# A change to a kernel

A Trainium2 kernel in raw Bass. Each change is traced through the code before it is run; then its result is given, and at the end why.

## The inputs

From the reference program:

~~~python
D_MODEL = 1024
BATCH = 1
SEQ = 256
DEPTH = 1
NORM_EPS = 1e-5
GLA_HEADS = 4
GLA_DK = 128
GLA_DV = 256
GLA_GATE_RANK = 16
GLA_TAU = 16.0
GLA_CHUNK = 64
SWA_Q_HEADS = 16
SWA_KV_HEADS = 2
SWA_GROUP = SWA_Q_HEADS // SWA_KV_HEADS
SWA_HEAD_DIM = 64
SWA_WINDOW = 128
ROPE_THETA = 10000.0
N_EXPERTS = 32
TOP_K = 4
D_FF = D_MODEL
SWIGLU_LIMIT = 7.0
SWIGLU_ALPHA = 1.702
MOE_BLOCK = 256
SPLIT_SIZES = (
    GLA_HEADS * GLA_DK,
    GLA_HEADS * GLA_DK,
    GLA_HEADS * GLA_DV,
    GLA_HEADS * GLA_DV,
    GLA_GATE_RANK,
    SWA_Q_HEADS * SWA_HEAD_DIM,
    SWA_KV_HEADS * SWA_HEAD_DIM,
    SWA_KV_HEADS * SWA_HEAD_DIM,
    D_MODEL,
    D_MODEL,
)
D_IN = sum(SPLIT_SIZES)
kernel_name = "hybrid_gla_swa_sink_moe"
_drawn_inputs = setup_inputs
def setup_inputs(seed: int = 0) -> dict:
    key = jax.random.key(seed)
    ks = jax.random.split(key, 20)
    f32 = jnp.float32
    L = DEPTH
    def nrm(k, shape, scale):
        return jax.random.normal(k, shape, f32) * scale
    return {
        "x": nrm(ks[0], (BATCH, SEQ, D_MODEL), 1.0),
        "g_mix": 1.0 + nrm(ks[1], (L, D_MODEL), 0.02),
        "w_in": nrm(ks[2], (L, D_MODEL, D_IN), D_MODEL ** -0.5),
        "b_in": nrm(ks[3], (L, D_IN), 0.02),
        "w_gla_gate": nrm(ks[4], (L, GLA_GATE_RANK, GLA_HEADS * GLA_DK), GLA_GATE_RANK ** -0.5),
        "b_gla_gate": nrm(ks[5], (L, GLA_HEADS * GLA_DK), 0.5),
        "g_gla_head": 1.0 + nrm(ks[6], (L, GLA_DV), 0.02),
        "w_gla_out": nrm(ks[7], (L, GLA_HEADS * GLA_DV, D_MODEL), (GLA_HEADS * GLA_DV) ** -0.5),
        "sinks": nrm(ks[8], (L, SWA_Q_HEADS), 1.0),
        "w_swa_out": nrm(ks[9], (L, SWA_Q_HEADS * SWA_HEAD_DIM, D_MODEL), (SWA_Q_HEADS * SWA_HEAD_DIM) ** -0.5),
        "w_out": nrm(ks[10], (L, D_MODEL, D_MODEL), D_MODEL ** -0.5),
        "g_ffn": 1.0 + nrm(ks[11], (L, D_MODEL), 0.02),
        "w_router": nrm(ks[12], (L, D_MODEL, N_EXPERTS), D_MODEL ** -0.5),
        "b_router": nrm(ks[13], (L, N_EXPERTS), 0.01),
        "w_e1": nrm(ks[14], (L, N_EXPERTS, D_MODEL, 2 * D_FF), D_MODEL ** -0.5),
        "b_e1": nrm(ks[15], (L, N_EXPERTS, 2 * D_FF), 0.01),
        "w_e2": nrm(ks[16], (L, N_EXPERTS, D_FF, D_MODEL), D_FF ** -0.5),
        "b_e2": nrm(ks[17], (L, N_EXPERTS, D_MODEL), 0.01),
        "g_final": 1.0 + nrm(ks[18], (D_MODEL,), 0.02),
    }
def setup_inputs(seed=0):
    import zlib
    import numpy as np
    out = dict(_drawn_inputs(seed))
    spreads = {}
    factors = {'g_gla_head': 3.36, 'sinks': 3.502, 'b_e1': 8.0, 'b_e2': 8.0, 'g_final': 2.907}
    for name, (base, spread) in spreads.items():
        noise = np.random.default_rng([zlib.crc32(name.encode()), seed]).standard_normal(out[name].shape)
        drawn = base * np.exp(spread * noise) if base else spread * noise
        out[name] = __import__('jax').numpy.asarray(drawn.astype(out[name].dtype))
    for name, factor in factors.items():
        out[name] = (out[name] * factor).astype(out[name].dtype)
    return out
~~~

## The kernel

This version passes the check below. Parts that the changes do not touch are left out, as marked.

~~~python
from contextlib import ExitStack
import numpy as np
import concourse.bass as bass
from concourse import mybir
ALU = mybir.AluOpType
ACT = mybir.ActivationFunctionType
F32 = mybir.dt.float32
F32R = mybir.dt.float32r
BF16 = mybir.dt.bfloat16
U32 = mybir.dt.uint32
I32 = mybir.dt.int32
AX_X = mybir.AxisListType.X
P = 128
D = 1024
SEQ = 256
TT = SEQ // P
KT = D // P
# ... lines 18 to 30 left out
NE = 32
TOPK = 4
SLOTS = 64
PASSES = SEQ // SLOTS
# ... lines 35 to 37 left out
BW = 512
# ... lines 39 to 43 left out
HTL_SLOT = 0
CH1, CH2 = 8, 4
CH = CH1 + CH2
# ... lines 47 to 55 left out
TOKEN_MAJOR = {"sq0", "sq1", "skv", "gv0", "gv1", "gr0", "gr1", "wo0", "wo1"}
BIAS_ROWS = ["sq0", "sq1", "skv", "gv0", "gv1", "gr0", "gr1"]
NPJ = 3
C_GMIX, C_BQ, C_BK, C_BGA, C_BGB, C_BGATE, C_GFFN, C_BLR = 0, 8, 12, 16, 24, 32, 36, 44
NCV = 45
# ... lines 61 to 73 stand in the diff
def tables():
    t = np.zeros((P, NTAB), np.float32)
    p = np.arange(P)[:, None]
    t[:, T_ID:T_ID + P] = np.eye(P)
    s = np.arange(SEQ)[None, :]
    t[:, T_SWA:T_SWA + SEQ] = np.where((s > p) & (s <= p + P), 0.0, NEG)
# ... lines 80 to 92 left out
def program(nc, x, wblk, wskv, wgate, cv, rows, brow, tab, wrout, be1, be2, gfin, wexp, out):
    with ExitStack() as ctx:
        def sb(name, shape, dt=F32):
            return ctx.enter_context(nc.sbuf_tensor(name, shape, dt))
        def sem(name):
            return ctx.enter_context(nc.semaphore(name))
        shapes = {"HT": [P, KT, SEQ], "GV": [P, TT, D], "GR": [P, TT, D], "SQ": [P, TT, D], "SQR": [P, TT, D]}
        with ExitStack() as rounded:
            slots_R = [rounded.enter_context(nc.sbuf_tensor(f"slot{n}_R", [P, SLOTW], F32R)) for n in range(NSLOT)]
            HT_R, GV_R, GR_R, SQ_R, SQR_R = [
                rounded.enter_context(nc.sbuf_tensor(name + "_R", shape, F32R)) for name, shape in shapes.items()]
        ring = sb("ring", [P, NSLOT * SLOTW])
        HT = sb("HT", shapes["HT"])
        GV = sb("GV", shapes["GV"])
# ... lines 107 to 109 left out
        X = sb("X", [P, TT, D])
        SIG = sb("SIG", [P, D])
# ... lines 112 to 115 left out
        BRW = sb("BRW", [P, 2, BW])
        CV = sb("CV", [P, NCV])
        ROW = sb("ROW", [P, NROW])
        TAB = sb("TAB", [P, NTAB])
# ... lines 120 to 133 left out
        ident = TAB[:, T_ID:T_ID + P]
# ... lines 135 to 163 left out
        HTL, HTL_R = (slot(HTL_SLOT, r).rearrange("p (k t) -> p k t", k=KT) for r in (False, True))
        qT = feature(SQ)
        HT2 = (HT_R[:], HTL_R)
# ... lines 167 to 173 left out
        RK = GRf[:, 0:TT * 129].rearrange("p (i e) -> p i e", i=TT)
# ... lines 175 to 178 left out
        BIG = GRf[:, 712:712 + TT * NE].rearrange("p (i e) -> p i e", i=TT)
# ... lines 180 to 183 left out
        BE2 = BRW[0:3 * NE, :, SEQ:2 * SEQ].bitcast(BF16)
        SQRf = SQR[:].rearrange("p i d -> p (i d)")
        SQf = SQ[:].rearrange("p i d -> p (i d)")
        XP = [a.bitcast(BF16).rearrange("p (i d) -> p i d", i=TT)
              for a in (SQRf[:, 0:D], SQRf[:, D:2 * D], GRf[:, D:2 * D])]
        REST = SQf.rearrange("p (i d) -> p i d", i=TT)
# ... lines 190 to 193 left out
        Y = PTf[:, 512:1024]
        SELG = PTf[:, 1024:1280].rearrange("p (i r c) -> p i r c", i=TT, r=2)
        SEL = PTf[:, 1280:1344].bitcast(BF16).rearrange("p (i c) -> p i c", i=TT)
        SELE = PTf[0:3 * NE, 1344:1376].bitcast(BF16)
# ... lines 198 to 201 left out
        SELT = BRW
        OUTB = GV
        PS = ctx.enter_context(nc.psum_tensor("PS", [P, 8, 512], F32))
        def bk(b, w=512, p=P):
            return PS[0:p, b, 0:w]
        x_in, ident_in, tab_in, cv_in, row_in = sem("x_in"), sem("ident_in"), sem("tab_in"), sem("cv_in"), sem("row_in")
        wg_in, wr_in, be1_in, be2_in, gfin_in = sem("wg_in"), sem("wr_in"), sem("be1_in"), sem("be2_in"), sem("gfin_in")
        unit_in = [sem(f"unit_in{q}") for q in range(len(W_SLOTS))]
        hi_ready = sem("hi_ready")
        lo_v, lo_p = sem("lo_v"), sem("lo_p")
        first_used = sem("first_used")
        bias_in = [sem(f"bias_in{q}") for q in range(2)]
        pj_full = [sem(f"pj_full{b}") for b in range(NPJ)]
        pj_free = [sem(f"pj_free{b}") for b in range(NPJ)]
        ssq0, var0, sd0 = sem("ssq0"), sem("var0"), sem("sd0")
        diag_ready, rsr_full, xt_full, ht_raw, ht_hi, ht_ready = (
            sem("diag_ready"), sem("rsr_full"), sem("xt_full"), sem("ht_raw"), sem("ht_hi"), sem("ht_ready"))
        lr_full, lr_ready, z_full, z_ready = sem("lr_full"), sem("lr_ready"), sem("z_full"), sem("z_ready")
        qrot_ready, qt_full, qt_ready = sem("qrot_ready"), sem("qt_full"), sem("qt_ready")
        krot_ready, kt_full, kt_ready = sem("krot_ready"), sem("kt_full"), sem("kt_ready")
        gate_neg, gate_sp, decay_in, decay_out = sem("gate_neg"), sem("gate_sp"), sem("decay_in"), sem("decay_out")
        gla_ops, gla_sc, gla_pt, gla_o, gla_sq, gla_var, gla_sd, gla_oa = (
            sem("gla_ops"), sem("gla_sc"), sem("gla_pt"), sem("gla_o"), sem("gla_sq"), sem("gla_var"), sem("gla_sd"), sem("gla_oa"))
        gla_zero = sem("gla_zero")
        gr_sig, gr_ready = sem("gr_sig"), sem("gr_ready")
        oat_full, oat_hi, oat_lo = sem("oat_full"), sem("oat_hi"), sem("oat_lo")
# ... lines 228 to 233 stand in the diff
        mix_ready, mix_hi, mix_lo = sem("mix_ready"), sem("mix_hi"), sem("mix_lo")
        ssq1, var1, sd1, xn_ready, xnT_full, xnT_ready, lg_full = (
            sem("ssq1"), sem("var1"), sem("sd1"), sem("xn_ready"), sem("xnT_full"), sem("xnT_ready"), sem("lg_full"))
        top_ready, eg_ready, mask_ready, rank_full, gat_ready, gatT_full, gatT_ready, np_ready = (
            sem("top_ready"), sem("eg_ready"), sem("mask_ready"), sem("rank_full"), sem("gat_ready"), sem("gatT_full"), sem("gatT_ready"), sem("np_ready"))
        slot_in = [sem(f"slot_in{s}") for s in range(NSLOT)]
        chunk_used = sem("chunk_used")
        sel_ready, xg_full, xt_ready = sem("sel_ready"), sem("xg_full"), sem("xt_ready")
        u_read, glu_ready, sgm_ready, act_ready = sem("u_read"), sem("glu_ready"), sem("sgm_ready"), sem("act_ready")
        y_ready, at_full, at_ready = sem("y_ready"), sem("at_full"), sem("at_ready")
        selg_ready, selT_full, selT_a, selT_b = sem("selg_ready"), sem("selT_full"), sem("selT_a"), sem("selT_b")
        sele_ready, xp1, rest1, xp2, xp3, be1_ready = (
            sem("sele_ready"), sem("xp1"), sem("rest1"), sem("xp2"), sem("xp3"), sem("be1_ready"))
        moe_done, xf_ready, ssqf, varf, sdf, out_ready, out_done = (
            sem("moe_done"), sem("xf_ready"), sem("ssqf"), sem("varf"), sem("sdf"), sem("out_ready"), sem("out_done"))
        qt_cp, selg_raw, lin_ready = sem("qt_cp"), sem("selg_raw"), sem("lin_ready")
        dve_step, act_step = sem("dve_step"), sem("act_step")
# ... lines 251 to 253 left out
        def w_unit(u, rounded=False):
            return slot(W_SLOTS[w_slot(u)], rounded)[:, 0:unit_width(u)]
        def h_unit(u, rounded=False):
            return slot(H_SLOTS[(u - (NU - len(H_SLOTS))) % len(H_SLOTS)], rounded)[:, 0:unit_width(u)]
        def unit_width(u):
            return KH * (SKVW if BLOCKS[u // 2] == "skv" else BW)
        def by_pool(u):
# ... lines 261 to 267 stand in the diff
        def slot_of(c):
            s = (RING0 + c) % NSLOT
            return s, ring[:, s * SLOTW:(s + 1) * SLOTW]
        def multiplied(eng, u):
            if u % 2 == 0:
                eng.wait_ge(first_used, u // 2 + 1)
            elif BLOCKS[u // 2] == "skv":
                eng.wait_ge(lr_full, 1)
            else:
                eng.wait_ge(pj_full[u % NPJ], u // NPJ + 1)
        def evacuated(eng, u):
            eng.wait_ge(pj_free[u % NPJ], u // NPJ + 1)
# ... lines 280 to 286 stand in the diff
                s, dst = slot_of(c)
                if c == 0:
                    sp.wait_ge(gla_o, GH)
                    sp.wait_ge(sw_out, NGRP)
                if RING0 + c >= NSLOT and c < NSLOT:
                    if s == HTL_SLOT:
                        multiplied(sp, GATES_DONE - 1)
                    elif s in W_SLOTS:
                        multiplied(sp, NU - len(W_SLOTS) + W_SLOTS.index(s))
                    else:
                        multiplied(sp, NU - len(H_SLOTS) + H_SLOTS.index(s))
                if c >= NSLOT:
                    sp.wait_ge(chunk_used, c - NSLOT + 1)
                sp.dma_start(dst, wexp[c]).then_inc(slot_in[s], 16)
            early = 0
            for u in range(NU):
                if u >= len(W_SLOTS):
                    multiplied(sp, u - len(W_SLOTS))
                if BLOCKS[u // 2] == "skv":
                    sp.dma_start(w_unit(u), wskv[u % 2]).then_inc(unit_in[w_slot(u)], 16)
# ... lines 307 to 313 stand in the diff
                    last = BLOCKS.index(BIAS_ROWS[n - 2])
                    if u == 2 * last + 7:
                        evacuated(sp, 2 * last)
                        evacuated(sp, 2 * last + 1)
                        bias(n)
# ... lines 319 to 322 left out
            def load_body(turn, e0):
                for c in range(UNROLL * CH):
                    s, dst = slot_of(c)
                    sp.wait_ge(chunk_used, turn * (UNROLL * CH) + c - NSLOT + 1)
                    sp.dma_start(dst, wexp[e0 * CH + c]).then_inc(slot_in[s], 16)
# ... lines 328 to 331 left out
            sp.wait_ge(np_ready, 1)
            passes = sp.value_load(NBI[0:1, 0:1], min_val=1, max_val=PASSES)
            with sp.If(passes > 1):
                with sp.Fori(1, passes) as b:
                    with sp.Fori(0, NE // UNROLL) as i:
                        load_body(b * (NE // UNROLL) + i, i * UNROLL)
            for i in range(TT):
                sp.wait_ge(out_ready, i + 1)
                sp.dma_start(out[i * P:(i + 1) * P, BW:D], OUTB[:, i, BW:D]).then_inc(out_done, 16)
            sp.wait_ge(out_done, 2 * 16 * TT)
# ... lines 342 to 351 stand in the diff
            def gr_finish(u):
                n, m = (u - 14) // 2, u % 2
                part = GR[:, m, n * BW:(n + 1) * BW]
                pool.wait_ge(gr_sig, u - 13)
                nc.gpsimd.tensor_tensor(part, part, SIG[:, m * BW:(m + 1) * BW], ALU.mult).then_inc(gr_half, 1)
                pool.wait_ge(gr_half, u - 13)
                pv = part.rearrange("p (h d) -> p h d", h=2)
                nc.gpsimd.tensor_tensor(pv, pv, ROW[:, R_HEAD:R_HEAD + GDV].unsqueeze(1).broadcast_to([P, 2, GDV]),
                                        ALU.mult).then_inc(gr_ready, 1)
            for u in range(NU):
                if by_pool(u):
                    pool.wait_ge(hi_ready, u + 1)
                    nc.gpsimd.tensor_tensor(w_unit(u, True), w_unit(u), h_unit(u, True).bitcast(F32),
                                            ALU.subtract).then_inc(lo_p, 1)
# ... lines 366 to 377 left out
            pool.dma_start(SIG[:], gfin.partition_broadcast(P)).then_inc(gfin_in, 16)
            pool.wait_ge(xp1, 1)
            nc.gpsimd.tensor_tensor(REST[:, 1, :], xn[:, 1, :], XP[0][:, 1, :], ALU.subtract).then_inc(rp1, 1)
            pool.wait_ge(xp2, 1)
            nc.gpsimd.tensor_tensor(XP[2][:, 1, :], REST[:, 1, :], XP[1][:, 1, :], ALU.subtract).then_inc(rp2, 1)
        @block.tensor
# ... lines 384 to 396 stand in the diff
                          start=True, stop=True)
            last.then_inc(rsr_full, 1)
            usage = [0]
            def pj_bank():
# ... lines 401 to 405 left out
            def dense(i, hooks={}):
                name = BLOCKS[i]
                token = name in TOKEN_MAJOR
                src = {"gl": OA2, "sw": OB2, "wo": MIX2}.get(name[:2], HT2)
                w = KVW if name == "skv" else BW
                width = SKVW if name == "skv" else BW
                banks = []
                for kh in range(2):
                    u = 2 * i + kh
                    split_done(pe, u)
                    ws = (h_unit(u, True), w_unit(u, True))
# ... lines 417 to 423 stand in the diff
                                last = mm(dst, left(k, a), right(k, b), start=(kh == 0 and k == 0 and a + b == 0 and first),
                                          stop=(kh == 1 and k == KH - 1 and b == 1), skip_group_check=True)
                        return last
                    for half in range(2):
                        if kh == 0:
                            banks.append(pj_bank())
                        b = banks[half]
                        first = True
                        if token:
                            last = chain(bk(b, w), lambda k, p: src[p][:, KH * kh + k, half * P:(half + 1) * P],
# ... lines 434 to 444 left out
                        if half == 1 and name == "skv":
# ... lines 446 to 448 left out
                            last.then_inc(lr_full if kh else first_used, 1)
# ... lines 450 to 584 left out
            def logits(n):
                for k in range(KH * n, KH * (n + 1)):
                    if k % 2 == 0:
                        pe.wait_ge(xnT_ready, k // 2 + 1)
                    for i in range(TT):
                        last = mm(PS[:, 3 - i, 0:NE], xnT[:, k, i * P:(i + 1) * P], WR[:, k, :],
                                  start=(k == 0), stop=(k == KT - 1))
                return last
            pe.wait_ge(wr_in, 16)
# ... lines 594 to 599 stand in the diff
            mm(PS[:, 4, NE:2 * NE], tri, MK[:, 1, :], start=True, stop=False)
# ... lines 601 to 611 stand in the diff
                        last = mm(PS[:, 7, k * SLOTS:(k + 1) * SLOTS], XP[n // TT][:, n % TT, k * P:(k + 1) * P],
                                  SEL[:, n % TT, :], start=(n == 0), stop=(n == 3 * TT - 1))
                last.then_inc(xg_full, 1)
            def scatter(tiles=range(TT)):
                for i in tiles:
                    for n in range(2):
                        last = mm(bk(2 * i + n), SELT[:, n, i * P:(i + 1) * P], Y,
                                  start=False, stop=True, skip_group_check=True)
# ... lines 620 to 625 left out
            pe.wait_ge(xp3, 1)
# ... lines 627 to 633 left out
            with pe.Fori(0, passes) as b:
                with pe.Fori(0, NE // UNROLL) as it:
                    turn = b * (NE // UNROLL) + it
                    for j in range(UNROLL):
                        e = turn * UNROLL + j
                        def chunk(c):
                            s, data = slot_of(j * CH + c)
                            pe.wait_ge(slot_in[s], turn * 48 + 16 * ((j * CH + c) // NSLOT + 1))
                            return data
                        pe.wait_ge(sele_ready, e + 1)
                        pe.wait_ge(selT_a, e + 1)
# ... lines 645 to 658 stand in the diff
                        pe.wait_ge(sel_ready, e + 2)
                        gather()
                        pe.wait_ge(selg_ready, e + 1)
                        pe.wait_ge(u_read, e + 1)
                        for i in range(TT):
                            last = nc.tensor.transpose(PS[:, 5, i * P:(i + 1) * P], SELG[:, i], ident)
                        last.then_inc(selT_full, 1)
                        pe.wait_ge(act_ready, e + 2)
                        for q in range(4):
                            last = nc.tensor.transpose(PS[:, 4, q * P:(q + 1) * P], LIN[:, q * P:(q + 1) * P], ident)
                        last.then_inc(at_full, 1)
                        pe.wait_ge(at_ready, e + 1)
                        for c in range(CH2):
# ... lines 672 to 677 left out
                            last.then_inc(chunk_used, 1)
            total = passes * NE
            pe.wait_ge(y_ready, total + 1)
            pe.wait_ge(selT_a, total + 1)
            pe.wait_ge(selT_b, total + 1)
            for i in range(TT):
                scatter([i]).then_inc(moe_done, 1)
        @block.scalar
        def _(act):
            fn = nc.scalar.activation
            steps = [0]
            def link(ins):
                steps[0] += 1
                ins.then_inc(act_step, 1)
                act.wait_ge(act_step, steps[0])
            def split(u):
                landed(act, u)
# ... lines 695 to 701 stand in the diff
                steps[0] += 1
                act.wait_ge(act_step, steps[0])
# ... lines 704 to 710 stand in the diff
            split(0)
            for a in range(4):
                act.wait_ge(ht_raw, 2 * (a + 1))
                fn(HT_R[:, 2 * a:2 * a + 2, :], HTL[:, 2 * a:2 * a + 2, :], ACT.Copy).then_inc(ht_hi, 1)
                if a == 1:
# ... lines 716 to 720 left out
            fn(LRT[0:RANK, :], PS[0:RANK, 3, 0:SEQ], ACT.Identity, bias=col(C_BLR, p=RANK)).then_inc(lr_ready, 1)
# ... lines 722 to 737 left out
            fn(W1, W1, ACT.Ln, bias=1.0).then_inc(gate_sp, 1)
# ... lines 739 to 742 left out
            for a in range(2):
                act.wait_ge(qt_full, a + 1)
                fn(qT[:, 2 * a:2 * a + 2, :], PS[:, 4 + a, :].rearrange("p (k t) -> p k t", k=2), ACT.Copy).then_inc(qt_cp, 1)
            split(13)
            def swa_exp(n):
# ... lines 748 to 753 left out
                fn(S_ES[q], S_DS[q], ACT.Exp).then_inc(sw_exp, 1)
# ... lines 755 to 759 left out
            def gr_sigmoid(u):
# ... lines 761 to 764 left out
                fn(SIG[:, m * BW:(m + 1) * BW], GR[:, m, n * BW:(n + 1) * BW], ACT.Sigmoid).then_inc(gr_sig, 1)
            def decays():
# ... lines 767 to 770 left out
                fn(v0[:, :, P:SEQ], b0[:, :, P:SEQ], ACT.Exp, scale=1.0 / TAU).then_inc(decay_out, 1)
                for n, w in ((2, W1), (3, W2)):
                    act.wait_ge(decay_in, n)
                    fn(w, w, ACT.Exp, scale=1.0 / TAU).then_inc(decay_out, 1)
                act.wait_ge(decay_in, 4)
                act.wait_ge(decay_out, 1)
                fn(B, TMP, ACT.Exp, scale=1.0 / TAU).then_inc(decay_out, 1)
                act.wait_ge(decay_out, 4)
                fn(TMP, TMP, ACT.Exp, scale=-1.0 / TAU).then_inc(decay_out, 1)
# ... lines 780 to 789 left out
            def high_t(dst, full, done):
                for a in range(4):
                    act.wait_ge(full, a + 1)
                    fn(dst[:, 2 * a:2 * a + 2, :], PS[:, 4 + a, :].rearrange("p (k t) -> p k t", k=2), ACT.Copy).then_inc(done, 1)
# ... lines 794 to 807 left out
            fn(S_GSD, S_GVAR, ACT.Sqrt).then_inc(gla_sd, 1)
# ... lines 809 to 816 left out
            for c in range(2):
                act.wait_ge(mix_ready, c + 1)
                fn(MIX2[0][:, 2 * c:2 * c + 2, :].rearrange("p k t -> p (k t)"), MIX[c], ACT.Copy).then_inc(mix_hi, 1)
            split(NU - 3)
            split(NU - 2)
            for c in range(2, 4):
                act.wait_ge(mix_ready, c + 1)
                fn(MIX2[0][:, 2 * c:2 * c + 2, :].rearrange("p k t -> p (k t)"), MIX[c], ACT.Copy).then_inc(mix_hi, 1)
# ... lines 825 to 832 left out
            fn(S_SD, S_VAR, ACT.Sqrt).then_inc(sd1, 1)
            for n, i in enumerate((1, 0)):
                act.wait_ge(xn_ready, n + 1)
                fn(XP[0][:, i, :], xn[:, i, :], ACT.Copy).then_inc(xp1, 1)
            act.wait_ge(rp1, 1)
            fn(XP[1][:, 1, :], REST[:, 1, :], ACT.Copy).then_inc(xp2, 1)
            act.wait_ge(rest1, 1)
            fn(XP[1][:, 0, :], REST[:, 0, :], ACT.Copy).then_inc(xp2, 1)
            for i in range(TT):
                act.wait_ge(top_ready, i + 1)
                fn(S_EG[i], S_V8[i][:, 0:TOPK], ACT.Exp, bias=S_NV[i], accum_out=S_ES4[i]).then_inc(eg_ready, 1)
            act.wait_ge(np_ready, 1)
            passes = act.value_load(NBI[0:1, 0:1], min_val=1, max_val=PASSES)
            with act.Fori(0, passes) as b:
                with act.Fori(0, NE) as e:
                    done = b * NE + e
                    act.wait_ge(glu_ready, done + 1)
                    fn(SGM, GLU, ACT.Sigmoid, scale=ALPHA).then_inc(sgm_ready, 1)
                    act.wait_ge(selT_full, done + 1)
                    fn(SELT[0:SLOTS, 0, 0:SEQ], PS[0:SLOTS, 5, 0:SEQ], ACT.Copy).then_inc(selT_a, 1)
                    act.wait_ge(at_full, done + 1)
                    fn(AT, bk(4), ACT.Copy).then_inc(at_ready, 1)
                    act.wait_ge(chunk_used, done * CH + CH)
# ... lines 856 to 864 stand in the diff
                act.wait_ge(rsf, i + 1)
                act.wait_ge(xg_ready, 2 * i + 1)
                fn(OUTB[:, i, 0:BW], X[:, i, 0:BW], ACT.Copy, scale=S_RS[:, i:i + 1]).then_inc(out_a, 1)
                act.wait_ge(out_a, i + 1)
                act.dma_start(out[i * P:(i + 1) * P, 0:BW], OUTB[:, i, 0:BW]).then_inc(out_done, 16)
        @block.vector
        def _(dve):
            v = nc.vector
            steps = [0]
            def link(ins):
                steps[0] += 1
                ins.then_inc(dve_step, 1)
                dve.wait_ge(dve_step, steps[0])
            def mean_eps(ssq, var, n, count_sem, count, done):
                dve.wait_ge(count_sem, count)
                v.tensor_scalar(var, ssq, 1.0 / n, EPS, ALU.mult, ALU.add).then_inc(done, 1)
            def rest(u):
                dve.wait_ge(hi_ready, u + 1)
                v.tensor_tensor(w_unit(u, True), w_unit(u), h_unit(u, True).bitcast(F32), ALU.subtract).then_inc(lo_v, 1)
            mean_eps(S_SS, S_VAR, D, ssq0, TT, var0)
            dve.wait_ge(sd0, 1)
            link(v.reciprocal(S_RS, S_SD))
            dve.wait_ge(ident_in, 16)
            for i in range(TT):
                v.tensor_scalar(DIAG[:, i * P:(i + 1) * P], ident, S_RS[:, i:i + 1], None, ALU.mult).then_inc(diag_ready, 1)
            dve.wait_ge(cv_in, 16)
            dve.wait_ge(rsr_full, 1)
            link(v.tensor_copy(RSR, PS[:, 3, 0:SEQ]))
            for a in range(4):
                dve.wait_ge(xt_full, a + 1)
# ... lines 895 to 908 stand in the diff
                places = [dst[(base + n) % 3 * NE:((base + n) % 3 + 1) * NE] for n in range(3)]
                if part == 2:
                    v.tensor_copy(places[0], raw).then_inc(done, 1)
                else:
                    link(v.tensor_copy(places[0], raw))
                    link(v.tensor_copy(places[2 - part], places[0]))
                    link(v.tensor_tensor(raw, raw, places[0], ALU.subtract))
# ... lines 916 to 920 left out
            def token_major(u, dst, w, done=None):
# ... lines 922 to 925 left out
                v.tensor_tensor(dst, bk(u % NPJ, w), BRW[:, n % 2, 0:w], ALU.add).then_inc(pj_free[u % NPJ], 1)
            cos = TAB[:, T_COS:T_COS + TT * HALF].rearrange("p (i d) -> p i d", i=TT)
            sin = TAB[:, T_SIN:T_SIN + TT * HALF].rearrange("p (i d) -> p i d", i=TT)
            def rotate(src, dst, n, i, done):
# ... lines 930 to 942 left out
                last.then_inc(done, 1)
                dve.wait_ge(done, i + 1)
# ... lines 945 to 949 left out
            dve.wait_ge(tab_in, 16)
# ... lines 951 to 967 left out
            def decay_exponents():
                bh = B.rearrange("p (h t) -> p h t", h=GH)
                v.tensor_tensor(W0.rearrange("p (h t) -> p h t", h=GH)[:, :, 0:P],
                                bh[:, :, P - 1:P].broadcast_to([P, GH, P]), bh[:, :, 0:P], ALU.subtract).then_inc(decay_in, 1)
                for w, half in ((W1, 64), (W2, 32)):
# ... lines 973 to 977 left out
                    v.tensor_tensor(wv[:, :, 1, :], bv[:, :, 1, :], ref, ALU.subtract).then_inc(decay_in, 1)
# ... lines 979 to 982 left out
            def decay_products(level):
                if level == 0:
# ... lines 985 to 989 left out
                    v.scalar_tensor_tensor(a[:, :, P:SEQ], a[:, :, P:SEQ], GSCALE, q[:, :, P:SEQ], ALU.mult, ALU.mult).then_inc(gla_ops, 1)
                elif level < 3:
                    w, half = ((W1, 64), (W2, 32))[level - 1]
# ... lines 993 to 995 left out
                    v.scalar_tensor_tensor(a[:, :, 1, :], a[:, :, 1, :], GSCALE, q[:, :, 1, :], ALU.mult, ALU.mult).then_inc(gla_ops, 1)
                else:
                    dve.wait_ge(decay_out, 5)
                    dve.wait_ge(gla_ops, 3)
                    v.scalar_tensor_tensor(GQT, B, GSCALE, GQT, ALU.mult, ALU.mult).then_inc(gla_ops, 1)
                    v.tensor_tensor(GKT, TMP, GKT, ALU.mult).then_inc(gla_ops, 1)
# ... lines 1002 to 1072 left out
            def rest_t(pair, full, done):
                dve.wait_ge(full, 4)
                for a in range(4):
# ... lines 1076 to 1080 left out
                    v.tensor_tensor(pair[1][:, 2 * a:2 * a + 2, :], PS[:, 4 + a, :].rearrange("p (k t) -> p k t", k=2), hi,
                                    ALU.subtract).then_inc(done, 1)
# ... lines 1083 to 1102 left out
            for h in range(GH):
                for i in range(TT):
                    g = GR[:, i, h * GDV:(h + 1) * GDV]
                    n = TT * h + i
                    v.scalar_tensor_tensor(g, PS[:, 4 + h, i * GDV:(i + 1) * GDV], S_GRS[:, n:n + 1], g,
                                           ALU.mult, ALU.mult).then_inc(gla_oa, 1)
# ... lines 1109 to 1112 left out
            for i in (13, 14):
                for half in range(2):
# ... lines 1115 to 1117 left out
                    v.tensor_tensor(MIX[c], bk(u % NPJ), MIX[c], ALU.mult).then_inc(pj_free[u % NPJ], 1)
                biases(i - 13)
                rest(2 * i + 6)
            def mix_rest(c):
                dve.wait_ge(mix_hi, c + 1)
                v.tensor_tensor(MIX2[1][:, 2 * c:2 * c + 2, :].rearrange("p k t -> p (k t)"), MIX[c],
                                MIX2[0][:, 2 * c:2 * c + 2, :].bitcast(F32).rearrange("p k t -> p (k t)"),
                                ALU.subtract).then_inc(mix_lo, 1)
            for i in (15, 16):
                for half in range(2):
# ... lines 1128 to 1130 left out
                    v.tensor_tensor(GB[c], bk(u % NPJ), GB[c], ALU.mult).then_inc(pj_free[u % NPJ], 1)
                    evacuated(dve, u)
                    v.tensor_tensor(MIX[c], MIX[c], GB[c], ALU.add).then_inc(mix_ready, 1)
                for half in range(2):
                    mix_rest(2 * (i - 15) + half)
                if i == 15:
                    biases(2)
                    v.memset(Y, 0.0).then_inc(y_ready, 1)
                    rest(36)
            v.memset(SELT[:, 0, 0:SEQ], 0.0).then_inc(selT_a, 1)
            v.memset(SELT[:, 1, 0:SEQ], 0.0).then_inc(selT_b, 1)
            gffn = col(C_GFFN, KT)
            for i in (17, 18):
                for m in range(TT):
                    u = 2 * i + m
                    xs = X[:, m, (i - 17) * BW:(i - 16) * BW]
                    dve.wait_ge(pj_full[u % NPJ], u // NPJ + 1)
                    v.tensor_tensor(xs, bk(u % NPJ), xs, ALU.add).then_inc(pj_free[u % NPJ], 1)
                if i == 18:
                    dve.wait_ge(ssq1, 2 * TT)
                    link(v.tensor_reduce(S_SS, S_SQ.rearrange("p (i n) -> p i n", i=TT), AX_X, ALU.add))
                    v.tensor_scalar(S_VAR, S_SS, 1.0 / D, EPS, ALU.mult, ALU.add).then_inc(var1, 1)
                for a in range(2 * (i - 17), 2 * (i - 16)):
                    dve.wait_ge(xnT_full, a + 1)
                    v.tensor_tensor(xnT[:, 2 * a:2 * a + 2, :], PS[:, 4 + a, :].rearrange("p (k t) -> p k t", k=2),
                                    gffn[:, 2 * a:2 * a + 2].unsqueeze(2).broadcast_to([P, 2, SEQ]), ALU.mult).then_inc(xnT_ready, 1)
            dve.wait_ge(sd1, 1)
            link(v.reciprocal(S_RS, S_SD))
            def norm(i):
                v.tensor_scalar(xn[:, i, :], X[:, i, :], S_RS[:, i:i + 1], None, ALU.mult).then_inc(xn_ready, 1)
            norm(1)
            dve.wait_ge(lg_full, 1)
# ... lines 1163 to 1170 stand in the diff
            for i in range(TT):
                v.tensor_scalar(S_NV[i], S_V8[i][:, 0:1], -1.0, None, ALU.mult).then_inc(top_ready, 1)
                last = v.max_index(IDX[i][:], S_V8[i], LG[:, i, :])
            link(last)
            for i in range(TT):
                last = v.tensor_copy(S_IF[i], IDX[i][:])
            link(last)
            top = [P, TT, TOPK, NE]
            experts = TAB[:, T_IOTA:T_IOTA + NE].unsqueeze(1).unsqueeze(1).broadcast_to(top)
            indices = SM[:, 114:114 + 8 * TT].rearrange("p (i k) -> p i k", i=TT)[:, :, 0:TOPK]
            link(v.tensor_tensor(OH, experts, indices.unsqueeze(3).broadcast_to(top), ALU.is_equal))
            v.tensor_reduce(MK, OH.rearrange("p i k e -> p i e k"), AX_X, ALU.add).then_inc(mask_ready, 1)
            dve.wait_ge(xp1, 2)
# ... lines 1184 to 1197 stand in the diff
                return a.broadcast_to([P, a.shape[1], SLOTS])
            def spread2(a):
                return a.unsqueeze(3).broadcast_to([P, TT, 2, SLOTS])
            def hot(a):
# ... lines 1202 to 1207 stand in the diff
            v.tensor_copy(NBI[:], S_NP).then_inc(np_ready, 1)
            x_bank = PS[:, 7, :].rearrange("p (k c) -> p k c", k=KT)
            dve.wait_ge(xg_full, 1)
            v.tensor_tensor(XT, x_bank, spread(gffn.unsqueeze(2)), ALU.mult).then_inc(xt_ready, 1)
            dve.wait_ge(eg_ready, TT)
            for i in range(TT):
                last = v.reciprocal(S_RG[i], S_ES4[i])
            link(last)
            for i in range(TT):
                last = v.tensor_scalar(S_GT[i], S_EG[i], S_RG[i], None, ALU.mult)
            link(last)
            gates = SM[:, 144:144 + 4 * TT].rearrange("p (i k) -> p i k", i=TT)
            link(v.tensor_tensor(OG, OH, gates.unsqueeze(3).broadcast_to(top), ALU.mult))
            link(v.tensor_reduce(GT_, OG.rearrange("p i k e -> p i e k"), AX_X, ALU.add))
            dve.wait_ge(xp3, 1)
            dve.wait_ge(rp2, 1)
            v.memset(LIN, 0.0).then_inc(act_ready, 1)
            dve.wait_ge(np_ready, 1)
            passes = dve.value_load(NBI[0:1, 0:1], min_val=1, max_val=PASSES)
# ... lines 1227 to 1233 stand in the diff
                    dve.wait_ge(selg_raw, done + 1)
                    v.tensor_tensor(SELG, SELG, spread2(GT_[:, :, bass.ds(e, 1)]), ALU.mult).then_inc(selg_ready, 1)
                    dve.wait_ge(chunk_used, done * CH + CH1)
                    dve.wait_ge(act_ready, done + 1)
                    v.tensor_scalar(GLU, bk(4), LIMIT, None, ALU.min).then_inc(glu_ready, 1)
                    v.tensor_scalar(LIN, bk(5), -LIMIT, LIMIT, ALU.max, ALU.min).then_inc(u_read, 1)
                    dve.wait_ge(glu_ready, done + 1)
                    dve.wait_ge(u_read, done + 1)
                    v.scalar_tensor_tensor(LIN, LIN, 1.0, GLU, ALU.add, ALU.mult).then_inc(lin_ready, 1)
                    dve.wait_ge(lin_ready, done + 1)
                    dve.wait_ge(sgm_ready, done + 1)
                    v.tensor_tensor(LIN, LIN, SGM, ALU.mult).then_inc(act_ready, 1)
                    dve.wait_ge(xg_full, done + 2)
                    v.tensor_tensor(XT, x_bank, spread(gffn.unsqueeze(2)), ALU.mult).then_inc(xt_ready, 1)
                    dve.wait_ge(selT_full, done + 1)
                    v.tensor_copy(SELT[SLOTS:P, 1, 0:SEQ], PS[SLOTS:P, 5, 0:SEQ]).then_inc(selT_b, 1)
            dve.wait_ge(gfin_in, 16)
# ... lines 1251 to 1265 stand in the diff
                dve.wait_ge(xg_ready, 2 * i + 2)
                v.tensor_scalar(OUTB[:, i, BW:D], X[:, i, BW:D], S_RS[:, i:i + 1], None, ALU.mult).then_inc(out_ready, 1)
def kernel(**inputs):
    import concourse.bacc as bacc
    from concourse.bass_utils import run_bass_kernel_spmd
# ... lines 1271 to 1332 left out
~~~

## The check

Each version is built for the chip and then run in the instruction-level simulator with its race detector on. The run must end, and the outputs must be finite and agree with the reference within bounds. A version can fail by a data race, a semaphore race, a deadlock, NaN or inf, wrong values, a read of memory that it has not written, or a refusal by the build. The simulator fills memory that was never written with NaN and refuses most reads of bytes that still belong to an earlier tile. The race detector takes semaphore waits and drains, with what follows from them, as order. Queue order serves between TensorE's matmuls and transposes, except in the row-tile case below; on another engine it does not order a compute instruction's write after an earlier compute instruction's read, whatever the distance. It also counts as data races, when nothing orders them, two engines on one PSUM bank and 32-partition quadrant, reads included; two matmuls from different row tiles of one tiling mode into one bank and quadrant; and two Pool instructions in which different Q7 cores both read or both write the same 16 partitions, the cores being counted from each operand's start partition. A wait on an engine's compute instruction covers its earlier compute instructions. Most reads of SBUF or PSUM bytes last written under another tensor's name are refused, padding included.

## Change 1, to the kernel above

~~~diff
--- before.py
+++ after.py
@@ -61,13 +61,13 @@
 R_SINK, R_HEAD, R_ROUTER = 0, 16, 272
 NROW = 304
 T_ID = 0
-T_SWA = T_ID + P
+T_ONE = T_ID + P
+T_SWA = T_ONE + P
 T_DIAG = T_SWA + SEQ
 T_COS = T_DIAG + 32
 T_SIN = T_COS + TT * HALF
 T_TRI = T_SIN + TT * HALF
-T_ONE = T_TRI + P
-T_IOTA = T_ONE + P
+T_IOTA = T_TRI + P
 T_THR = T_IOTA + SLOTS
 T_HOT = T_THR + PASSES
 NTAB = T_HOT + NE
@@ -228,6 +228,7 @@
         obt_full, obt_hi, obt_lo = sem("obt_full"), sem("obt_hi"), sem("obt_lo")
         sw_s, sw_masked, sw_max, sw_exp = sem("sw_s"), sem("sw_masked"), sem("sw_max"), sem("sw_exp")
         sw_t, sw_ptA, sw_ptV, sw_o, sw_out = sem("sw_t"), sem("sw_ptA"), sem("sw_ptV"), sem("sw_o"), sem("sw_out")
+        x_in1, lg_read = sem("x_in1"), sem("lg_read")
         rsf, xg_ready, out_a = sem("rsf"), sem("xg_ready"), sem("out_a")
         ht_lo_p, gr_half, be2_ready, ssqh, rp1, rp2 = (
             sem("ht_lo_p"), sem("gr_half"), sem("be2_ready"), sem("ssqh"), sem("rp1"), sem("rp2"))
@@ -261,7 +262,9 @@
             return u % 2 == 1 or u == 18
         def split_done(eng, u):
             n = sum(by_pool(m) == by_pool(u) for m in range(u + 1))
-            eng.wait_ge(lo_p if by_pool(u) else lo_v, n)
+            eng.wait_ge(lo_p if by_pool(u) else lo_v, n + by_pool(u))
+            if u == 0:
+                eng.wait_ge(lo_p, 1)
         def landed(eng, u):
             fills = sum(w_slot(n) == w_slot(u) for n in range(u + 1))
             eng.wait_ge(unit_in[w_slot(u)], 16 * fills)
@@ -280,7 +283,7 @@
         @block.sync
         def _(sp):
             for i in range(TT):
-                sp.dma_start(X[:, i, :], x[i * P:(i + 1) * P, :]).then_inc(x_in, 16)
+                sp.dma_start(X[:, i, :], x[i * P:(i + 1) * P, :]).then_inc((x_in, x_in1)[i], 16)
             def bias(n):
                 sp.dma_start(BRW[:, n % 2, :], brow[n:n + 1, :].partition_broadcast(P)).then_inc(bias_in[n % 2], 16)
             def first_chunk(c):
@@ -307,7 +310,7 @@
                 else:
                     sp.dma_start(w_unit(u), wblk[u - 2 * (u >= 6)]).then_inc(unit_in[w_slot(u)], 16)
                 if u == 0:
-                    sp.dma_start(TAB[:, P:NTAB], tab[:, P:NTAB]).then_inc(tab_in, 16)
+                    sp.dma_start(TAB[:, T_SWA:NTAB], tab[:, T_SWA:NTAB]).then_inc(tab_in, 16)
                 if u in (1, 2):
                     bias(u - 1)
                 for n in range(2, len(BIAS_ROWS)):
@@ -342,10 +345,10 @@
         @block.gpsimd
         def _(pool):
             nc.gpsimd.memset(PTG[:], 0.0).then_inc(gla_zero, 1)
-            for n in range(2):
-                pool.wait_ge(ht_hi, n + 1)
-                nc.gpsimd.tensor_tensor(HT2[1][:, 2 * n:2 * n + 2, :], HTL[:, 2 * n:2 * n + 2, :],
-                                        HT_R[:, 2 * n:2 * n + 2, :].bitcast(F32), ALU.subtract).then_inc(ht_lo_p, 1)
+            pool.wait_ge(hi_ready, 1)
+            half = unit_width(0) // 2
+            nc.gpsimd.tensor_tensor(w_unit(0, True)[:, half:2 * half], w_unit(0)[:, half:2 * half],
+                                    h_unit(0, True)[:, half:2 * half].bitcast(F32), ALU.subtract).then_inc(lo_p, 1)
             pool.dma_start(ROW[:], rows.partition_broadcast(P)).then_inc(row_in, 16)
             pool.dma_start(WG[0:RANK, :], wgate).then_inc(wg_in, 16)
             pool.dma_start(WR[:], wrout).then_inc(wr_in, 16)
@@ -384,13 +387,13 @@
         def _(pe):
             mm = nc.tensor.matmul
             pe.wait_ge(ident_in, 16)
-            pe.wait_ge(x_in, 16 * TT)
+            pe.wait_ge(x_in, 16)
+            pe.wait_ge(x_in1, 16)
             for a in range(4):
                 for q in range(4):
                     k, i = 2 * a + q // 2, q % 2
                     last = nc.tensor.transpose(PS[:, 4 + a, q * P:(q + 1) * P], X[:, i, k * P:(k + 1) * P], ident)
                 last.then_inc(xt_full, 1)
-            pe.wait_ge(tab_in, 16)
             pe.wait_ge(diag_ready, TT)
             for i in range(TT):
                 last = mm(PS[:, 3, i * P:(i + 1) * P], TAB[:, T_ONE:T_ONE + P], DIAG[:, i * P:(i + 1) * P],
@@ -417,7 +420,7 @@
                     if name[:2] == "wo":
                         pe.wait_ge(mix_lo, 2 * (kh + 1))
                     if i == 0:
-                        pe.wait_ge(ht_ready if kh else ht_lo_p, 2)
+                        pe.wait_ge(ht_ready, 2 * (kh + 1))
                     def chain(dst, left, right):
                         for k in range(KH):
                             for a, b in ((0, 0), (1, 0), (0, 1)):
@@ -594,6 +597,11 @@
             dense(NB - 1, {(0, 1): [lambda: new_x_t(0)], (1, 0): [lambda: logits(0)]})
             new_x_t(1)
             logits(1).then_inc(lg_full, 1)
+            for i in range(TT):
+                if i == 1:
+                    pe.wait_ge(lg_read, 1)
+                for n in range(2):
+                    mm(bk(2 * i + n), ident, X[:, i, n * BW:(n + 1) * BW], start=True, stop=True, skip_group_check=True)
             tri, ones = TAB[:, T_TRI:T_TRI + P], TAB[:, T_ONE:T_ONE + P]
             pe.wait_ge(mask_ready, 1)
             mm(PS[:, 4, 0:NE], tri, MK[:, 0, :], start=True, stop=True)
@@ -601,11 +609,6 @@
             mm(PS[:, 4, NE:2 * NE], ones, MK[:, 0, :], start=False, stop=True)
             mm(PS[:, 4, 2 * NE:3 * NE], ones, MK[:, 0, :], start=True, stop=False)
             mm(PS[:, 4, 2 * NE:3 * NE], ones, MK[:, 1, :], start=False, stop=True).then_inc(rank_full, 1)
-            pe.wait_ge(y_ready, 1)
-            pe.wait_ge(selT_a, 1)
-            for n in range(4):
-                last = mm(bk(n), SELT[:, 0, 0:P // 2].bitcast(BF16), Y[:, 0:256].bitcast(BF16),
-                          start=True, stop=True, skip_group_check=True)
             def gather():
                 for k in range(KT):
                     for n in range(3 * TT):
@@ -645,14 +648,15 @@
                         pe.wait_ge(selT_b, e + 1)
                         for n in range(2):
                             both_halves(4 + n, SELE, BE1[:, n * D:(n + 1) * D], True, False)
-                        pe.wait_ge(y_ready, e + 1)
-                        for g in range(2):
-                            mm(PS[g * SLOTS:(g + 1) * SLOTS, 6, :], SELE, BE2[:, g, :], start=True, stop=False)
                         pe.wait_ge(xt_ready, e + 1)
                         for c in range(CH1):
                             w = chunk(c)
                             for n in range(2):
                                 last = both_halves(4 + n, XT[:, c, :], w[:, n * D:(n + 1) * D], False, c == CH1 - 1)
+                            if c == 1:
+                                pe.wait_ge(y_ready, e + 1)
+                                for g in range(2):
+                                    last = mm(PS[g * SLOTS:(g + 1) * SLOTS, 6, :], SELE, BE2[:, g, :], start=True, stop=False)
                             last.then_inc(chunk_used, 1)
                             if c == 1:
                                 scatter()
@@ -695,7 +699,7 @@
                 if u >= len(H_SLOTS):
                     multiplied(act, u - len(H_SLOTS))
                 fn(h_unit(u, True), w_unit(u), ACT.Copy).then_inc(hi_ready, 1)
-            act.dma_start(TAB[:, T_ID:T_ID + P], tab[:, T_ID:T_ID + P]).then_inc(ident_in, 16)
+            act.dma_start(TAB[:, 0:T_SWA], tab[:, 0:T_SWA]).then_inc(ident_in, 16)
             act.dma_start(CV[:], cv).then_inc(cv_in, 16)
             def preload(func):
                 fn(S_PRE, TAB[:, T_ID:T_ID + 1], func).then_inc(act_step, 1)
@@ -704,7 +708,7 @@
             act.wait_ge(ident_in, 16)
             preload(ACT.Sqrt)
             for i in range(TT):
-                act.wait_ge(x_in, 16 * TT)
+                act.wait_ge((x_in, x_in1)[i], 16)
                 fn(SQ[:, i, :], X[:, i, :], ACT.Square, accum_out=S_SS[:, i:i + 1]).then_inc(ssq0, 1)
             act.wait_ge(var0, 1)
             fn(S_SD, S_VAR, ACT.Sqrt).then_inc(sd0, 1)
@@ -856,9 +860,9 @@
                     fn(Y, bk(6), ACT.Copy).then_inc(y_ready, 1)
             preload(ACT.Sqrt)
             for i in range(TT):
+                act.wait_ge(moe_done, i + 1)
                 for n in range(2):
-                    act.wait_ge(xf_ready, 2 * i + n + 1)
-                    fn(OUTB[:, i, n * BW:(n + 1) * BW], X[:, i, n * BW:(n + 1) * BW], ACT.Square,
+                    fn(OUTB[:, i, n * BW:(n + 1) * BW], bk(2 * i + n), ACT.Square,
                        accum_out=S_SQ[:, 2 * i + n:2 * i + n + 1]).then_inc(ssqf, 1)
                 act.wait_ge(varf, i + 1)
                 fn(S_SD[:, i:i + 1], S_VAR[:, i:i + 1], ACT.Sqrt).then_inc(sdf, 1)
@@ -895,14 +899,16 @@
                 for k in range(2 * a, 2 * a + 2):
                     v.scalar_tensor_tensor(HTL[:, k, :], PS[:, 4 + a, (k % 2) * SEQ:(k % 2 + 1) * SEQ],
                                            col(C_GMIX + k), RSR, ALU.mult, ALU.mult).then_inc(ht_raw, 1)
-                if a == 3:
+                if a == 1 or a == 3:
                     for n in range(a - 1, a + 1):
                         dve.wait_ge(ht_hi, n + 1)
                         v.tensor_tensor(HT2[1][:, 2 * n:2 * n + 2, :], HTL[:, 2 * n:2 * n + 2, :],
-                                        HT_R[:, 2 * n:2 * n + 2, :].bitcast(F32),
-                                        ALU.subtract).then_inc(ht_ready, 1)
+                                        HT_R[:, 2 * n:2 * n + 2, :].bitcast(F32), ALU.subtract).then_inc(ht_ready, 1)
                 if a == 1:
-                    rest(0)
+                    half = unit_width(0) // 2
+                    dve.wait_ge(hi_ready, 1)
+                    v.tensor_tensor(w_unit(0, True)[:, 0:half], w_unit(0)[:, 0:half],
+                                    h_unit(0, True)[:, 0:half].bitcast(F32), ALU.subtract).then_inc(lo_v, 1)
             rest(2)
             rest(4)
             def bias_part(part, dst, raw, base, done):
@@ -1163,8 +1169,9 @@
             for i in range(TT):
                 last = v.scalar_tensor_tensor(LG[:, i, :], PS[:, 3 - i, 0:NE], S_RS[:, i:i + 1],
                                               ROW[:, R_ROUTER:R_ROUTER + NE], ALU.mult, ALU.add)
+            last.then_inc(lg_read, 1)
             norm(0)
-            link(last)
+            dve.wait_ge(lg_read, 1)
             for i in range(TT):
                 last = v.max(S_V8[i], LG[:, i, :])
             link(last)
@@ -1184,14 +1191,8 @@
             v.tensor_tensor(REST[:, 0, :], xn[:, 0, :], XP[0][:, 0, :], ALU.subtract).then_inc(rest1, 1)
             dve.wait_ge(mask_ready, 1)
             link(v.tensor_scalar(BIG, MK, -1e6, 1e6, ALU.mult, ALU.add))
-            dve.wait_ge(xp2, 2)
-            v.tensor_tensor(XP[2][:, 0, :], REST[:, 0, :], XP[1][:, 0, :], ALU.subtract).then_inc(xp3, 1)
             dve.wait_ge(rank_full, 1)
-            link(v.tensor_tensor(BIG, BIG, PS[:, 4, 0:TT * NE].rearrange("p (i e) -> p i e", i=TT), ALU.add))
-            v.memset(RK[:, :, PASSES * NE:PASSES * NE + 1], 1e6)
-            for b in range(PASSES):
-                last = v.tensor_scalar(RK[:, :, b * NE:(b + 1) * NE], BIG, float(-b * SLOTS), None, ALU.add)
-            link(last)
+            link(v.tensor_tensor(RK[:, :, 0:NE], BIG, PS[:, 4, 0:TT * NE].rearrange("p (i e) -> p i e", i=TT), ALU.add))
             iota = TAB[:, T_IOTA:T_IOTA + SLOTS].unsqueeze(1).broadcast_to([P, TT, SLOTS])
             iota2 = TAB[:, T_IOTA:T_IOTA + SLOTS].unsqueeze(1).unsqueeze(1).broadcast_to([P, TT, 2, SLOTS])
             def spread(a):
@@ -1202,6 +1203,12 @@
                 return TAB[0:3 * NE, a].broadcast_to([3 * NE, SLOTS])
             v.tensor_tensor(SEL, iota, spread(RK[:, :, 0:1]), ALU.is_equal).then_inc(sel_ready, 1)
             v.tensor_copy(SELE, hot(slice(T_HOT, T_HOT + 1))).then_inc(sele_ready, 1)
+            dve.wait_ge(xp2, 2)
+            v.tensor_tensor(XP[2][:, 0, :], REST[:, 0, :], XP[1][:, 0, :], ALU.subtract).then_inc(xp3, 1)
+            v.memset(RK[:, :, PASSES * NE:PASSES * NE + 1], 1e6)
+            for b in range(1, PASSES):
+                last = v.tensor_scalar(RK[:, :, b * NE:(b + 1) * NE], RK[:, :, 0:NE], float(-b * SLOTS), None, ALU.add)
+            link(last)
             link(v.tensor_reduce(S_CNT, PS[:, 4, 2 * NE:3 * NE], AX_X, ALU.max))
             link(v.tensor_scalar(S_CMP, TAB[:, T_THR:T_THR + PASSES], S_CNT, None, ALU.is_lt))
             link(v.tensor_reduce(S_NP, S_CMP, AX_X, ALU.add))
@@ -1227,7 +1234,7 @@
             with dve.Fori(0, passes) as b:
                 with dve.Fori(0, NE) as e:
                     done = b * NE + e
-                    dve.wait_ge(chunk_used, done * CH + 1)
+                    dve.wait_ge(chunk_used, done * CH + 2)
                     v.tensor_tensor(SEL, iota, spread(RK[:, :, bass.ds(done + 1, 1)]), ALU.is_equal).then_inc(sel_ready, 1)
                     v.tensor_tensor(SELG, iota2, spread2(RK[:, :, bass.ds(done, 1)]), ALU.is_equal).then_inc(selg_raw, 1)
                     v.tensor_copy(SELE, hot(bass.ds(T_HOT + (e + 1) % NE, 1))).then_inc(sele_ready, 1)
@@ -1251,15 +1258,12 @@
             for i in range(TT):
                 dve.wait_ge(moe_done, i + 1)
                 for n in range(2):
-                    xs = X[:, i, n * BW:(n + 1) * BW]
-                    v.tensor_tensor(xs, bk(2 * i + n), xs, ALU.add).then_inc(xf_ready, 1)
-                for n in range(2):
                     dve.wait_ge(ssqf, 2 * i + n + 1)
-                    xs = X[:, i, n * BW:(n + 1) * BW]
                     if n == 1:
                         link(v.tensor_tensor(S_SS[:, i:i + 1], S_SQ[:, 2 * i:2 * i + 1], S_SQ[:, 2 * i + 1:2 * i + 2], ALU.add))
                         v.tensor_scalar(S_VAR[:, i:i + 1], S_SS[:, i:i + 1], 1.0 / D, EPS, ALU.mult, ALU.add).then_inc(varf, 1)
-                    v.tensor_tensor(xs, xs, SIG[:, n * BW:(n + 1) * BW], ALU.mult).then_inc(xg_ready, 1)
+                    v.tensor_tensor(X[:, i, n * BW:(n + 1) * BW], bk(2 * i + n), SIG[:, n * BW:(n + 1) * BW],
+                                    ALU.mult).then_inc(xg_ready, 1)
                 dve.wait_ge(sdf, i + 1)
                 v.reciprocal(S_RS[:, i:i + 1], S_SD[:, i:i + 1]).then_inc(rsf, 1)
                 dve.wait_ge(rsf, i + 1)
~~~

### Trace

1. Hunks in order:
   - Table columns: `T_ONE` moves to 128:256, `T_SWA` starts at 256.
   - New semaphores `x_in1` and `lg_read`.
   - `split_done`: Pool units wait one higher on `lo_p`; unit 0 waits on both counters.
   - The second X DMA signals `x_in1`; `tab_in` covers 256:NTAB.
   - Pool takes half of unit 0's low part instead of the HTL low parts 0 and 1.
   - PE: two x waits, `tab_in` wait gone, `ht_ready` at 2 and 4.
   - PE: `ident`@X into banks 0–3 replaces the zero matmuls and their `y_ready`/`selT_a` waits.
   - Loop: the bank 6 bias matmuls move to c == 1.
   - ACT: DMA of TAB 0:256; Square per `x_in`/`x_in1`; final Square from PSUM.
   - DVE: HTL parts for a == 1 too, half of unit 0, `lg_read`, RK built in two parts, `xp3` later, loop wait +2, final product from PSUM.

2. Tables. Does PE read the ones before they land? `TAB[:, 0:T_SWA]` is 256 columns on `ident_in`, and PE does `pe.wait_ge(ident_in, 16)` first. The two DMAs write disjoint columns. The printed `tri` use follows `mask_ready`, raised by DVE after `dve.wait_ge(tab_in, 16)`. NTAB is unchanged. PE table uses in left-out lines are not judged.

3. X arrival. Each semaphore gets exactly one DMA of 16, and every changed waiter asks for 16. PE waits on both before a transpose; ACT tile 0 waits on `x_in`, tile 1 on `x_in1`. This removes a shared count and introduces no ambiguous one.

4. Unit 0. `half = unit_width(0) // 2`; DVE writes 0:half, Pool half:2*half, both after `hi_ready` 1. ACT's read of `w_unit(0)` is finished by then. The bytes read come from the ring name and from the rounded h slot, the same names as in `rest`. Counts: Pool adds 1 for unit 0, then unit 1 makes 2; `split_done(1)` has n = 1, so it waits for 2. Unit 18: odd units 1..17 are nine, plus 18 is ten, wait 11; Pool has raised 11. Unit 2 is DVE's: lo_v n = 2, matching unit 0's half and `rest(2)`. Unit 0: lo_v 1 and lo_p 1. Counts agree.

5. HTL. Can DVE block at a == 1? It needs `ht_hi` 2; ACT raises that after `ht_raw` 4, which DVE has given with k = 0..3. ACT's `split(0)` needs only the weight DMA. So `ht_ready` is 2 after a == 1 and 4 after a == 3. PE kh = 0 reads k 0..3 and waits 2; kh = 1 waits 4. The DVE in-place write into HTL_R follows ACT's read by `ht_hi`.

6. The seed matmuls. `ident` is 128×128 and X's slice is 512 fp32 columns, one bank each, `start=True`; the product is X itself. Is X final, and are banks 0 and 1 free? Units 36 and 37 use banks 0 and 1. `logits(1)` waits `xnT_ready` 3 and 4; DVE raises those at i = 18 after both adds `v.tensor_tensor(xs, bk(u % NPJ), xs, ALU.add)`. A wait on that later DVE instruction covers the adds, so both the X data and the bank reads are complete.

7. Banks 2 and 3 hold logits for i = 1 and i = 0. DVE reads both before `last.then_inc(lg_read, 1)` on the second read. PE writes bank 2 only after `pe.wait_ge(lg_read, 1)`. For i = 0 it writes 0 and 1 while DVE reads 2 and 3, so the banks differ. Could this cycle? DVE's reads need `lg_full`, raised before the seeds. No cycle. DVE's `v.max` of LG waits on `lg_read` in place of the old link.

8. The removed `y_ready` and `selT_a` waits protected reads of Y and SELT. First surviving reads are in `scatter()` at c == 1, trip 0: `selT_a` 1 and `selT_b` 1 precede the trip's matmuls, `y_ready` 1 sits just before. Scatter has `start=False`; by the Trainium skill's PSUM page a matmul write leaves the bits set, so it adds onto X. Trip 0 adds zero.

9. Bank 6 move. Trip e: ACT reads bank 6 for trip e−1 after `chunk_used` 12e and raises `y_ready` to e+1; PE waits for e+1 before the restart. Trip 0 has the memset's 1, trip 5 needs 6, and the last is the same. `last` is rebound to the bias matmul before `then_inc(chunk_used)`; PE completes matmuls in order, so chunk 1's readers are covered and the trip still adds 12.

10. SELE is read at c == 1 now. Does DVE overwrite it too early? DVE waits `done * CH + 2`; the second increment of trip e is on the last bias matmul, which reads SELE. Trip 0: 2; trip 5: 62. PE reaches c == 1 without anything DVE produces later in that trip: `xt_ready` e+1, `sele_ready` e+1 and `selT_b` e+1 are from before. No hang.

11. RK. `RK[:, :, 0:NE]` = BIG + rank, linked before SEL reads column 0. Subtracting zero was the old b = 0 case, so values match. Columns 32..127 then derive from 0:32 with −64b, disjoint writes, and `link(last)` covers these and the memset of column 128. In the loop, indices reach at most 127 + 1 = 128.

12. `xp3` later: the write of XP[2][:,0] still follows `xp2` 2, whose ACT instruction waited `rest1`, so REST is visible. RK spans GRf 0:258 and XP[2] 1024:2048, no overlap. PE waits `xp3`. ACT's `xp2` needs Pool's `rp1`, which needs `xp1`; none needs SEL. `S_CNT` still reads bank 4 before `np_ready`, which gates the loop's writes there through `passes`, as DVE waits `np_ready` after its copy; the PE load itself is left out.

13. Final stage, i = 0: ACT reads banks 0 then 1 after `moe_done` 1, while PE may write 2 and 3. DVE reads bank 0 after `ssqf` 1 and bank 1 after `ssqf` 2, each after ACT has left that bank. For i = 1 the thresholds are 3 and 4. One PSUM input and one SBUF input is legal on DVE; ACT may read PSUM.

14. What did `xf_ready` protect? ACT's write to OUTB (GV) and its read of X. ACT no longer reads X. GV's earlier DVE and PE readers precede `moe_done`, which follows `selT_b` at its final count. DVE's X write follows PE's seed reads by `moe_done`. DVE's OUTB half is written after `ssqf` 2i+2, ACT's Square of the same half. ACT's final copy waits `rsf`, behind that. The chain varf, sdf, rsf has no cycle.

15. Numerically, X enters the fp32 accumulator first and the expert sums follow; the sum of squares and the product both see the complete row. Only rounding order differs.

16. Nothing found breaks order or counts. The riskiest new access is the seed into banks 2 and 3 over the logits, closed by `pe.wait_ge(lg_read, 1)`; next is SELE's later read, closed by the `+ 2`. The left-out lines could hold another use of a changed semaphore, but no printed line suggests one. The forecast is a pass.

Verdict before the run: it passes the check (chance of passing: 91 in 100).

### Result

The version passed the check.

## Why change 1 passed

A near version failed with a data race:

~~~text
PsumBankConflict: PSUM bank conflict (core 0): Activation READ(PS) and the earlier DVE READ(PS) both use PSUM bank 0, partitions 0-31, and nothing orders them: the earlier instruction is DVE instruction #607 and engine Activation is only synchronized with DVE instructions through #606.
Prior Instruction I-4914 : DVE TensorTensor wait:S[moe_done]>=1 out=[dt.float32@X_set:[[2048, 128], [1, 512]]] in=[dt.float32@PS_set:[[4096, 128], [1, 512]], dt.float32@SIG_set:[[1024, 128], [1, 512]]] op=AluOpType.mult  update:S[xg_ready]++1
[cut]
~~~

From that version to this one:

~~~diff
--- before.py
+++ after.py
@@ -62,11 +62,11 @@
 NROW = 304
 T_ID = 0
-T_SWA = T_ID + P
+T_ONE = T_ID + P
+T_SWA = T_ONE + P
 T_DIAG = T_SWA + SEQ
 T_COS = T_DIAG + 32
 T_SIN = T_COS + TT * HALF
 T_TRI = T_SIN + TT * HALF
-T_ONE = T_TRI + P
-T_IOTA = T_ONE + P
+T_IOTA = T_TRI + P
 T_THR = T_IOTA + SLOTS
 T_HOT = T_THR + PASSES
@@ -311,5 +311,5 @@
                     sp.dma_start(w_unit(u), wblk[u - 2 * (u >= 6)]).then_inc(unit_in[w_slot(u)], 16)
                 if u == 0:
-                    sp.dma_start(TAB[:, P:NTAB], tab[:, P:NTAB]).then_inc(tab_in, 16)
+                    sp.dma_start(TAB[:, T_SWA:NTAB], tab[:, T_SWA:NTAB]).then_inc(tab_in, 16)
                 if u in (1, 2):
                     bias(u - 1)
@@ -395,5 +395,4 @@
                     last = nc.tensor.transpose(PS[:, 4 + a, q * P:(q + 1) * P], X[:, i, k * P:(k + 1) * P], ident)
                 last.then_inc(xt_full, 1)
-            pe.wait_ge(tab_in, 16)
             pe.wait_ge(diag_ready, TT)
             for i in range(TT):
@@ -701,5 +700,5 @@
                     multiplied(act, u - len(H_SLOTS))
                 fn(h_unit(u, True), w_unit(u), ACT.Copy).then_inc(hi_ready, 1)
-            act.dma_start(TAB[:, T_ID:T_ID + P], tab[:, T_ID:T_ID + P]).then_inc(ident_in, 16)
+            act.dma_start(TAB[:, 0:T_SWA], tab[:, 0:T_SWA]).then_inc(ident_in, 16)
             act.dma_start(CV[:], cv).then_inc(cv_in, 16)
             def preload(func):
@@ -1260,6 +1259,6 @@
                 dve.wait_ge(moe_done, i + 1)
                 for n in range(2):
+                    dve.wait_ge(ssqf, 2 * i + n + 1)
                     if n == 1:
-                        dve.wait_ge(ssqf, 2 * (i + 1))
                         link(v.tensor_tensor(S_SS[:, i:i + 1], S_SQ[:, 2 * i:2 * i + 1], S_SQ[:, 2 * i + 1:2 * i + 2], ALU.add))
                         v.tensor_scalar(S_VAR[:, i:i + 1], S_SS[:, i:i + 1], 1.0 / D, EPS, ALU.mult, ALU.add).then_inc(varf, 1)
~~~

The easiest place to break is the final stage. Change 1 makes ACT's Square read `bk(2 * i + n)` and DVE's product with `SIG` read the same bank. Both engines are released by the same `moe_done` count, `i + 1`, so that wait puts no order between them.

`dve.wait_ge(ssqf, 2 * i + n + 1)`, placed before either value of `n` is handled, keeps it right. DVE reads banks 0, 1, 2 and 3 only after `ssqf` reaches 1, 2, 3 and 4, and each count is raised by the Square that has just read that bank.

The near version waited on `ssqf` only under `if n == 1`, so its `n == 0` product started on `moe_done` alone. The message shows this: the prior DVE TensorTensor waits for `moe_done` >= 1, reads PS and raises `xg_ready`, and an ACT read of bank 0 is unordered with it. The ACT instruction is not printed; it is likely the Square of `bk(0)`.

The deciding rule, from the message and the PSUM skill page, is that two engines on one bank and quadrant need an order even when both only read. On trn2 such a read pair raises `PSUM_COLLISION` by that page; the near version on a chip was not run. The kernel before change 1 had DVE alone read these banks there, and ACT squared X after `xf_ready`.

The trace in hindsight. The forecast was right. Step 13 decided it: `ssqf` 1 and 2 put DVE on banks 0 and 1 after ACT has left them, and 3 and 4 do the same for banks 2 and 3. Step 14 is false in "ACT no longer reads X". Only the Square stopped reading X; ACT's final Copy still reads `X[:, i, 0:BW]`, ordered by `act.wait_ge(xg_ready, 2 * i + 1)`. Step 16 ranks the seed into banks 2 and 3 as riskiest, while the near version broke at the final reads. Steps 2 and 12 left PE's table uses in left-out lines and its load of `passes` unjudged; the pass settles both for the simulator.

To carry over. When a change moves a second engine's operand from SBUF to a PSUM bank that another engine also reads, check that every loop trip orders the two reads, not only the trip in which a result is consumed. A shared wait on the producer gives no order between its two readers.
